# A change to a kernel

A Trainium2 kernel in Tile. Each change is traced through the code before it is run; then its result is given, and at the end why.

## The inputs

From the reference program:

~~~python
D_MODEL = 2048
BATCH = 1
SEQ = 256
DEPTH = 2
RMS_EPS = 1e-5
HEAD_DIM = 64
SWA_Q_HEADS = (D_MODEL // 2) // HEAD_DIM
SWA_GQA_RATIO = 4
SWA_KV_HEADS = SWA_Q_HEADS // SWA_GQA_RATIO
SWA_GROUP = SWA_Q_HEADS // SWA_KV_HEADS
WINDOW = 128
BLOCK = 128
MLSTM_HEADS = 4
MLSTM_V_DIM = (D_MODEL // 2) // MLSTM_HEADS
MLSTM_QK_DIM = MLSTM_V_DIM // 2
MLSTM_CHUNK = 128
GATE_SOFTCAP = 15.0
FOX_HEAD_DIM = 128
FOX_HEADS = D_MODEL // FOX_HEAD_DIM
FOX_BLOCK = 128
FFN_HIDDEN = -(-(8 * D_MODEL) // (3 * 256)) * 256
EVEN_SIZES = (SWA_Q_HEADS * HEAD_DIM, SWA_KV_HEADS * HEAD_DIM, SWA_KV_HEADS * HEAD_DIM,
              MLSTM_HEADS * MLSTM_QK_DIM, MLSTM_HEADS * MLSTM_QK_DIM,
              MLSTM_HEADS * MLSTM_V_DIM, MLSTM_HEADS * MLSTM_V_DIM,
              MLSTM_HEADS, MLSTM_HEADS)
EVEN_IN = sum(EVEN_SIZES)
EVEN_MIX = SWA_Q_HEADS * HEAD_DIM + MLSTM_HEADS * MLSTM_V_DIM
FOX_IN = sum(FOX_SIZES)
FOX_MIX = FOX_HEADS * FOX_HEAD_DIM
def setup_inputs(seed: int = 0) -> dict:
    key = jax.random.key(seed)
    ks = jax.random.split(key, 18)
    f32 = jnp.float32
    n_even = (DEPTH + 1) // 2
    n_odd = DEPTH // 2
    nrm = lambda k, shape, s: s * jax.random.normal(k, shape, f32)
    return {
        'x': nrm(ks[0], (BATCH, SEQ, D_MODEL), 1.0),
        'norm_mix': 1.0 + nrm(ks[1], (DEPTH, D_MODEL), 0.02),
        'norm_ffn': 1.0 + nrm(ks[2], (DEPTH, D_MODEL), 0.02),
        'norm_final': 1.0 + nrm(ks[3], (D_MODEL,), 0.02),
        'w_in_even': nrm(ks[4], (n_even, D_MODEL, EVEN_IN), D_MODEL ** -0.5),
        'w_out_even': nrm(ks[5], (n_even, EVEN_MIX, D_MODEL), EVEN_MIX ** -0.5),
        'swa_sinks': nrm(ks[6], (n_even, SWA_Q_HEADS), 0.5),
        'mlstm_b_i': nrm(ks[7], (n_even, MLSTM_HEADS), 0.1),
        'mlstm_b_f': jax.random.uniform(ks[8], (n_even, MLSTM_HEADS), f32, 3.0, 6.0),
        'mlstm_head_gain': 1.0 + nrm(ks[9], (n_even, MLSTM_HEADS * MLSTM_V_DIM), 0.02),
        'w_in_odd': nrm(ks[10], (n_odd, D_MODEL, FOX_IN), D_MODEL ** -0.5),
        'fox_b_f': jax.random.uniform(ks[11], (n_odd, FOX_HEADS), f32, 1.0, 4.0),
        'w_out_odd': nrm(ks[12], (n_odd, FOX_MIX, D_MODEL), FOX_MIX ** -0.5),
        'w_gate': nrm(ks[13], (DEPTH, D_MODEL, FFN_HIDDEN), D_MODEL ** -0.5),
        'w_up': nrm(ks[14], (DEPTH, D_MODEL, FFN_HIDDEN), D_MODEL ** -0.5),
        'w_down': nrm(ks[15], (DEPTH, FFN_HIDDEN, D_MODEL), FFN_HIDDEN ** -0.5),
    }
def setup_inputs(seed=0):
    import zlib
    import numpy as np
    out = dict(_drawn_inputs(seed))
    spreads = {}
    factors = {'norm_ffn': 2.854,
     'norm_final': 8.649,
     'swa_sinks': 2.866,
     'mlstm_b_i': 64.0,
     'mlstm_head_gain': 6.388}
    for name, (base, spread) in spreads.items():
        noise = np.random.default_rng([zlib.crc32(name.encode()), seed]).standard_normal(out[name].shape)
        drawn = base * np.exp(spread * noise) if base else spread * noise
        out[name] = __import__('jax').numpy.asarray(drawn.astype(out[name].dtype))
    for name, factor in factors.items():
        out[name] = (out[name] * factor).astype(out[name].dtype)
    return out
~~~

## The kernel

This version passes the check below. Parts that the changes do not touch are left out, as marked.

~~~python
from contextlib import ExitStack
import concourse.bass as bass
import concourse.tile as tile
from concourse import mybir
from concourse._compat import with_exitstack
F32 = mybir.dt.float32
BF16 = mybir.dt.bfloat16
F32R = mybir.dt.float32r
U16 = mybir.dt.uint16
AF = mybir.ActivationFunctionType
ALU = mybir.AluOpType
AX = mybir.AxisListType.X
PSUM = bass.MemoryType.PSUM
DRAM = bass.MemoryType.DRAM
P = 128
D = 2048
S = 256
NT = S // P
KT = D // P
FF = 5632
NB = 512
CK = 2
EPS = 1e-5
NEG = -1.0e30
SWA_H, HD, KVH = 16, 64, 4
ML_H, QK, VD = 4, 128, 256
FOX_H, FD = 16, 128
OFF_QS, OFF_KS = 0, 1024
OFF_QM, OFF_KM, OFF_VM, OFF_OM = 1536, 2048, 2560, 3584
CAP = 15.0
FILL = 24
ORDER = ((0, 0), (1, 1), (0, 2), (1, 3), (0, 4), (1, 5), (0, 6), (0, 7))
DOWN = {
    6: ((0, 0), (1, 1), (0, 2), (1, 3), (0, 4), (0, 5)),
    8: ((0, 0), (1, 1), (0, 2), (1, 3), (0, 4), (1, 5), (0, 6), (0, 7)),
}
MID = 6
MID_DOWN = 5
AHEAD = (5, 6)
MIX = ((0, 0), (1, 1), (0, 2), (1, 3), (0, 4), (1, 5), (0, 6), (0, 7))
NX = 3
W_RAWS = 4
LATER = (6, 10, 3, 5)
LATER_DOWN = (5, 6)
RAWS = 4
PARTS = (0, 3, 7, 11)
def mixed_of(order):
    return [p for w, p in order if w]
@with_exitstack
def trunk(
# ... lines 51 to 69 left out
):
    nc = tc.nc
    sp_ = ctx.enter_context(tc.tile_pool(name="split", bufs=1))
    xh = sp_.tile([P, KT, S], F32R, name="xh")
    xl = sp_.tile([P, KT, S], F32R, name="xl")
    mh = sp_.tile([P, KT, S], F32R, name="mh")
    ml = sp_.tile([P, KT, S], F32R, name="ml")
    wp = ctx.enter_context(tc.tile_pool(name="wp", bufs=6))
    wr = ctx.enter_context(tc.tile_pool(name="wr", bufs=4))
    cp = ctx.enter_context(tc.tile_pool(name="cp", bufs=1))
    sm = ctx.enter_context(tc.tile_pool(name="sm", bufs=2))
    fill = ctx.enter_context(tc.tile_pool(name="fill", bufs=1)).tile([P, FILL], F32, name="fill")
    nc.gpsimd.memset(fill[:, 0:8], 0.0)
    pa = ctx.enter_context(tc.tile_pool(name="pa", bufs=4, space=PSUM))
    pm = ctx.enter_context(tc.tile_pool(name="pm", bufs=4, space=PSUM))
    dp = ctx.enter_context(tc.tile_pool(name="dp", bufs=1, space=DRAM))
    warm = cp.tile([P, 1], F32, name="warm")
# ... lines 87 to 89 left out
    gp = early.enter_context(tc.tile_pool(name="gp", bufs=1))
    gn = [gp.tile([2 * KT, P], F32, name=f"gn{i}") for i in range(2)]
    nc.scalar.dma_start(gn[0], norm_mix.rearrange("l (k p) -> (l k) p", p=P))
    def load_raw(w, k0, c0, n, pool=wr, bufs=4):
        raw = pool.tile([P, CK, NB], F32, tag="raw", name="raw", bufs=bufs)
        nc.sync.dma_start(
            raw[:, :, 0:n], w[k0 * P : (k0 + CK) * P, c0 : c0 + n].rearrange("(k p) n -> p k n", p=P)
        )
        return raw
    wi = w_in_even[0]
    h = cp.tile([P, NT, D], F32, name="h")
# ... lines 101 to 106 left out
    ident = cp.tile([P, P], F32, name="ident")
# ... lines 108 to 111 left out
    ones = cp.tile([P, P], F32, name="ones")
    nc.gpsimd.memset(ones, 1.0)
    upper = cp.tile([P, P], F32, name="upper")
# ... lines 115 to 117 left out
    mhalf = cp.tile([P, 8], F32, name="mhalf")
    nc.gpsimd.memset(mhalf, -0.5)
    nc.gpsimd.dma_start(gn[1], norm_ffn.rearrange("l (k p) -> (l k) p", p=P))
    bias_g = cp.tile([P, 8], F32, name="bias_g")
    nc.gpsimd.dma_start(bias_g[:, 0:4], mlstm_b_i[0].partition_broadcast(P))
    nc.gpsimd.dma_start(bias_g[:, 4:8], mlstm_b_f[0].partition_broadcast(P))
    sink = cp.tile([P, SWA_H], F32, name="sink")
    nc.gpsimd.dma_start(sink, swa_sinks[0].partition_broadcast(P))
    bias_f = cp.tile([P, FOX_H], F32, name="bias_f")
    nc.gpsimd.dma_start(bias_f, fox_b_f[0].partition_broadcast(P))
    gT = cp.tile([P, 4 * KT], F32, name="gT")
    def gain_columns(i):
        pg = pm.tile([P, NB], F32, tag="pm", name="pg")
        nc.tensor.transpose(pg[:, 0 : 2 * KT], gn[i], ident[0 : 2 * KT, 0 : 2 * KT])
        nc.vector.tensor_copy(gT[:, 2 * i * KT : 2 * (i + 1) * KT], pg[:, 0 : 2 * KT])
    gain_columns(0)
    latest = [None]
    def load_chunk(w, k0, c0, n):
        raw = ahead.pop(0) if ahead else load_raw(w, k0, c0, n)
        return split_chunk(raw, n)
    def split_chunk(raw, n):
        hi = wp.tile([P, CK, NB], F32R, tag="hi", name="hi")
        lo = wp.tile([P, CK, NB], F32R, tag="lo", name="lo")
        latest[0] = nc.scalar.copy(hi[:, :, 0:n], raw[:, :, 0:n])
        nc.vector.tensor_tensor(
            out=lo[:, :, 0:n], in0=raw[:, :, 0:n], in1=hi[:, :, 0:n].bitcast(F32), op=ALU.subtract
        )
        return hi, lo
    def new_acc():
        return [pa.tile([P, NB], F32, tag="acc", name="acc") for _ in range(NT)]
    later = []
    def run_due(todo, step):
        while todo and todo[0][0] <= step:
            with tc.issue_after(latest[0].ins):
                todo.pop(0)[1]()
    def gemm(acc, lhs, w, c0, n, k_from, k_to, k_all, skew=1, step=0):
        k0 = k_from
        while k0 < k_to:
# ... lines 156 to 170 left out
            k0 += len(chunks) * CK
    def x_of(k):
        return xh[:, k, :], xl[:, k, :]
    def m_of(k):
        return mh[:, k, :], ml[:, k, :]
    def project(w, c0, n):
        acc = new_acc()
        gemm(acc, x_of, w, c0, n, 0, KT, KT)
        return acc
    sums = {}
    def square_sum(key, n):
        if n == 0:
            sums[key] = sm.tile([P, NT, 4], F32, tag="ss", name="ss")
        for t in range(NT):
            junk = sm.tile([P, NB], BF16, tag="junk", name="junk", bufs=1)
            nc.scalar.activation(
                junk, h[:, t, n * NB : (n + 1) * NB], AF.Square, accum_out=sums[key][:, t, n : n + 1]
            )
    def rstd(key):
        tot = sm.tile([P, NT], F32, tag="tot", name="tot")
        nc.vector.reduce_sum(tot, sums[key], axis=AX)
        nc.vector.tensor_scalar(tot, tot, 1.0 / D, EPS, op0=ALU.mult, op1=ALU.add)
        r = sm.tile([P, NT], F32, tag="r", name="r")
        nc.gpsimd.tensor_tensor(out=r, in0=tot, in1=mhalf[:, 0:NT], op=ALU.pow)
        return r
    def whole(hi, lo, pair):
        ks = slice(2 * pair, 2 * pair + 2)
        return lambda full: nc.vector.tensor_tensor(
            out=full, in0=hi[:, ks, :].bitcast(F32), in1=lo[:, ks, :].bitcast(F32), op=ALU.add
        )
    def sums_of(pool, sh, sl, copies, full=None, tags=("tmp", "tmp")):
        if full is None:
            full = pool.tile([P, 2, NT, P], F32, tag=tags[0], name="full")
            copies(full.rearrange("p i t q -> p i (t q)"))
        s = pool.tile([P, 4, P], F32, tag=tags[1], name="s4")
        nc.vector.tensor_tensor(out=s[:, 0, :], in0=full[:, 0, 1, :], in1=full[:, 1, 1, :], op=ALU.add)
        nc.vector.tensor_tensor(out=s[:, 1, :], in0=s[:, 0, :], in1=full[:, 0, 0, :], op=ALU.subtract)
        nc.vector.tensor_tensor(out=s[:, 2, :], in0=full[:, 0, 0, :], in1=full[:, 0, 1, :], op=ALU.subtract)
        nc.vector.tensor_tensor(out=s[:, 3, :], in0=full[:, 1, 0, :], in1=s[:, 1, :], op=ALU.subtract)
        split_plain(sh, sl, s)
    def split_scaled(idx, n, extra=None, joined=None):
        for half in range(2):
            if joined is None:
                pt = pm.tile([P, 2, NT, P], F32, tag="pm", name="pt")
# ... lines 215 to 229 left out
            if extra is not None and pair in mixed_of(ORDER):
                sh, sl, pool = extra
                j = mixed_of(ORDER).index(pair)
                def copies(full):
                    for i in range(2):
                        g = gT[:, idx * KT + 2 * pair + i : idx * KT + 2 * pair + i + 1]
                        nc.scalar.mul(full[:, i, :], pt[:, i, :, :].rearrange("p t q -> p (t q)"), g)
                sums_of(pool, sh[:, j, :, :], sl[:, j, :, :], copies)
    def split_turned(idx, n, flat, turned, extra=None):
        planes = flat.bitcast(U16).rearrange("p (b t n) -> p b t n", b=2, t=NT)
        hu = h[:, :, n * NB : (n + 1) * NB].bitcast(U16).rearrange("p t (n b) -> p t n b", b=2)
        for b in range(2):
            nc.scalar.copy(planes[:, b, :, :], hu[:, :, :, b])
            for t in range(NT):
                nc.sync.dma_start_transpose(turned[:, b, :, t, :], planes[:, b, t, :])
        def join():
            ju = flat.bitcast(U16).rearrange("p (n b) -> p n b", b=2)
            for b in range(2):
                nc.scalar.copy(ju[:, :, b], turned[:, b, :, :, :].rearrange("p k t q -> p (k t q)"))
            split_scaled(idx, n, extra, flat.rearrange("p (k s) -> p k s", k=4))
        return join
    def scrap(fp, n):
        if n % 2 == 0:
            box = fp.tile([P, 4, NB], F32, tag="c", name="box", bufs=1)
            halves = box[:, 0:2, :], box[:, 2:4, :]
        elif n == 3:
            halves = [fp.tile([P, 3, NB], F32, tag=f"sd{i}", name="box", bufs=1)[:, 0:CK, :] for i in range(2)]
        else:
            halves = [fp.tile([P, CK, NB], F32, tag="raw", name="box", bufs=RAWS) for _ in range(2)]
        flat, turned = (a.rearrange("p a n -> p (a n)") for a in halves)
        return flat, turned.bitcast(U16).rearrange("p (b k t q) -> p b k t q", b=2, t=NT, q=P)
    def split_plain(dst_h, dst_l, src):
        nc.scalar.copy(dst_h, src)
        nc.vector.tensor_tensor(out=dst_l, in0=src, in1=dst_h.bitcast(F32), op=ALU.subtract)
    def add_out(acc, n):
        for t in range(NT):
            o = h[:, t, n * NB : (n + 1) * NB]
            nc.vector.tensor_tensor(out=o, in0=acc[t], in1=o, op=ALU.add)
    def transpose_many(dst, srcs):
        m = len(srcs)
        pt = pm.tile([P, 4, P], F32, tag="pm", name="ptm")
        for i, s_ in enumerate(srcs):
            nc.tensor.transpose(pt[:, i, :], s_, ident)
        nc.vector.tensor_copy(dst, pt[:, 0:m, :])
    def attention(sp, q_of, k_of, v_of, dv, scale, bias0, bias1, k_tile, sinks=None, negc=None, s_bufs=2):
        s = sp.tile([P, 4, 3 * P], F32, tag="s", name="s", bufs=s_bufs)
        for b, cols, bias in ((0, P, bias0), (1, S, bias1)):
            pq = [pm.tile([P, 2, cols], F32, tag="pm", name=f"p{b}") for _ in range(2)]
            for j in range(4):
                nc.tensor.matmul(pq[j % 2][:, j // 2, :], q_of(j, b), k_of(j)[:, 0:cols], start=True, stop=True)
            for half in range(2):
                hs = slice(half, 4, 2)
                nc.vector.scalar_tensor_tensor(
                    out=s[:, hs, b * P : b * P + cols],
                    in0=pq[half],
                    scalar=scale,
                    in1=bias[:, hs, :],
                    op0=ALU.mult,
                    op1=ALU.add,
                )
        parts = (slice(0, P), slice(P, 3 * P))
        mx = sm.tile([P, NT, 4], F32, tag="mx", name="mx")
        for b in range(NT):
            nc.vector.reduce_max(mx[:, b, :], s[:, :, parts[b]], axis=AX)
        neg = sm.tile([P, NT, 4], F32, tag="neg", name="neg")
        den = sm.tile([P, NT, 4], F32, tag="den", name="den")
        if sinks is not None:
            sk = sinks[:, None, :].broadcast_to([P, NT, 4])
            nc.vector.tensor_tensor(out=mx, in0=mx, in1=sk, op=ALU.max)
            nc.vector.tensor_scalar(neg, mx, -1.0, None, op0=ALU.mult)
        else:
            nc.vector.tensor_tensor(out=mx, in0=mx, in1=negc, op=ALU.subtract)
            nc.vector.scalar_tensor_tensor(
                out=neg, in0=negc, scalar=-1.0, in1=mx, op0=ALU.mult, op1=ALU.subtract
            )
        for b in range(NT):
# ... lines 306 to 310 left out
        if sinks is not None:
            es = sm.tile([P, NT, 4], F32, tag="es", name="es")
            nc.vector.tensor_tensor(out=es, in0=neg, in1=sk, op=ALU.add)
            nc.scalar.activation(es, es, AF.Exp)
            nc.vector.tensor_tensor(out=den, in0=den, in1=es, op=ALU.add)
        rec = sm.tile([P, NT, 4], F32, tag="rec", name="rec")
        nc.vector.reciprocal(rec, den)
# ... lines 318 to 321 left out
        def rest():
            t0 = sp.tile([P, 4, S], F32, tag="t0", name="t0", bufs=1)
            t1 = sp.tile([P, 4, P], F32, tag="t1", name="t1", bufs=1)
            for half in range(2):
                pt = pm.tile([P, 2, S], F32, tag="pm", name="pp")
                for jj in range(2):
                    j = 2 * half + jj
                    for b in range(NT):
                        nc.tensor.transpose(pt[:, jj, b * P : (b + 1) * P], s[:, j, b * P : (b + 1) * P], ident)
                nc.scalar.copy(t0[:, 2 * half : 2 * half + 2, :], pt)
            pt = pm.tile([P, 4, P], F32, tag="pm", name="pp1")
            for j in range(4):
                nc.tensor.transpose(pt[:, j, :], s[:, j, 2 * P : 3 * P], ident)
            nc.vector.tensor_copy(t1, pt)
            def pv(po, j):
                nc.tensor.matmul(po, v_of(j, 0), t0[:, j, :], start=True, stop=False)
                nc.tensor.matmul(po[:, P : 2 * P], v_of(j, 1), t1[:, j, :], start=False, stop=True)
            per = P // dv
            for q in range(0, 4 // per, 2):
                po = pm.tile([P, 2, S], F32, tag="pm", name="po")
                for i in range(2):
                    for u in range(per):
                        pv(po[u * dv : (u + 1) * dv, i, :], (q + i) * per + u)
                ks = slice(k_tile + q, k_tile + q + 2)
                split_plain(mh[:, ks, :], ml[:, ks, :], po)
        return rest
    def spare_halves():
        return [
            tuple(
                m[:, 8 + 4 * a : 12 + 4 * a, :].rearrange("p k s -> p (k s)").rearrange("p (c n) -> p c n", c=2)
                for m in (mh, ml)
            )
            for a in range(2)
        ]
    def out_proj(w, idx, key, extra):
        last, rest = KT - 4, []
        for n0 in (0, 2):
            accs = [new_acc() for _ in range(2)]
            for i in range(2):
                gemm(accs[i], m_of, w, (n0 + i) * NB, NB, 0, last, KT, step=6 * i)
            for i in range(2):
                gemm(accs[i], m_of, w, (n0 + i) * NB, NB, last, KT, KT, step=6)
                add_out(accs[i], n0 + i)
                (later if n0 == 0 else rest).append(
                    (LATER[n0 + i], split_turned(idx, n0 + i, *scrap(extra[2], n0 + i), extra))
                )
                square_sum(key, n0 + i)
        return rest
    def three(o, ah, al, hi, lo, start, stop):
        nc.tensor.matmul(o, ah, hi, start=start, stop=False)
        nc.tensor.matmul(o, ah, lo, start=False, stop=False)
        nc.tensor.matmul(o, al, hi, start=False, stop=stop)
    def bank(par, name):
        return pm.tile([P, NB], F32, tag="pm", name=name) if par else pa.tile([P, NB], F32, tag="acc", name=name)
    def pair_group(fp, par, lhs, sums, mats, order, todo=(), halves=None):
        plain = [[bank(par, "acc") for _ in range(NT)] for _ in range(2)]
        todo = list(todo)
        prods = None
        kinds = [kind for kind, _ in order]
        t0, t1 = slice(0, P), slice(P, 2 * P)
        for pos, (kind, pair) in enumerate(order):
            k0 = 2 * pair
            if not kind:
                last = pos == len(order) - 1
                walk = [(i, t) for i in range(CK) for t in range(NT)]
                if last:
                    walk.sort(key=lambda it: it[1])
                for m, (w, c0) in enumerate(mats):
                    hi, lo = load_chunk(w, k0, c0, NB)
                    run_due(todo, pos)
                    for i, t in walk:
                        ah, al = lhs(k0 + i)
                        ts = slice(t * P, (t + 1) * P)
                        three(
                            plain[m][t], ah[:, ts], al[:, ts], hi[:, i, :], lo[:, i, :],
                            pos == 0 and i == 0, last and i == CK - 1,
                        )
                continue
            first, last = 1 not in kinds[:pos], 1 not in kinds[pos + 1 :]
            if first:
                prods = [bank(1 - par, "prod") for _ in range(4)]
            ra, rb = (load_raw(w, k0, c0, NB, fp, W_RAWS if halves else RAWS) for w, c0 in mats)
            hg, lg = split_chunk(ra, NB)
            run_due(todo, pos)
            t4 = ra if halves else fp.tile([P, 2, NB], F32, tag="t4", name="t4", bufs=1)
            ta, tb, tc_, td = (
                (ra[:, 0, :], rb[:, 0, :], rb[:, 1, :], ra[:, 1, :])
                if halves
                else (t4[:, 0, :], t4[:, 1, :], ra[:, 0, :], ra[:, 1, :])
            )
            hu = wp.tile([P, CK, NB], F32R, tag="hi", name="hi")
            lu = wp.tile([P, CK, NB], F32R, tag="lo", name="lo")
# ... lines 414 to 419 left out
            for src in (ra, rb) if halves else (t4, ra):
                if halves:
                    hs, ls = halves.pop(0)
                    halves.append((hs, ls))
                else:
                    hs = fp.tile([P, 2, NB], F32R, tag="ht", name="ht")
                    ls = fp.tile([P, 2, NB], F32R, tag="lt", name="lt")
                split_plain(hs, ls, src)
                parts.append((hs, ls))
            where = ((0, 0), (1, 0), (1, 1), (0, 1)) if halves else ((0, 0), (0, 1), (1, 0), (1, 1))
            ht = [parts[a][0][:, b, :] for a, b in where]
            lt = [parts[a][1][:, b, :] for a, b in where]
            sh, sl = sums(pair)
            xa, la = lhs(k0)
            xb, lb = lhs(k0 + 1)
            three(prods[0], xa[:, t0], la[:, t0], hg[:, 0, :], lg[:, 0, :], first, last)
            three(plain[0][0], xb[:, t0], lb[:, t0], hg[:, 1, :], lg[:, 1, :], False, False)
            three(plain[1][0], sh[:, 3, :], sl[:, 3, :], hu[:, 1, :], lu[:, 1, :], False, False)
            three(prods[1], sh[:, 0, :], sl[:, 0, :], ht[0], lt[0], first, last)
            three(prods[2], sh[:, 2, :], sl[:, 2, :], ht[1], lt[1], first, last)
            three(prods[3], sh[:, 1, :], sl[:, 1, :], ht[2], lt[2], first, last)
            three(plain[0][1], xb[:, t1], lb[:, t1], ht[3], lt[3], False, False)
        c = fp.tile([P, 4, NB], F32, tag="c", name="c", bufs=1)
        nc.scalar.copy(c[:, 0, :], prods[0])
        nc.vector.tensor_tensor(out=c[:, 2, :], in0=prods[3], in1=c[:, 0, :], op=ALU.add)
        nc.vector.tensor_tensor(out=c[:, 1, :], in0=prods[2], in1=c[:, 2, :], op=ALU.add)
        nc.vector.tensor_tensor(out=c[:, 3, :], in0=prods[1], in1=c[:, 1, :], op=ALU.add)
        nc.vector.tensor_tensor(out=c[:, 2, :], in0=prods[1], in1=c[:, 2, :], op=ALU.add)
        return plain, c
    def ffn(layer, fp, sx, sd, key, todo, idx_next=None, key_next=None, finish=None):
        r = rstd(key)
        def sums_x(pair):
            j = mixed_of(ORDER).index(pair)
            return sx[0][:, j, :, :], sx[1][:, j, :, :]
        for g0, g1 in zip(PARTS, PARTS[1:]):
            end = g1 == PARTS[-1]
            nk = 4 * (g1 - g0)
            order = DOWN[nk // 2]
            for g in range(g0, g1):
                par = (g1 - 1 - g) % 2
                plain, c = pair_group(
                    fp, par, x_of, sums_x, [(w_gate[layer], g * NB), (w_up[layer], g * NB)], ORDER, todo
                )
                todo = []
                for m in range(2):
                    for t in range(NT):
                        o = c[:, 2 * m + t, :]
                        nc.vector.tensor_tensor(out=o, in0=plain[m][t], in1=o, op=ALU.add)
                for t in range(NT):
                    nc.scalar.activation(c[:, t, :], c[:, t, :], AF.Silu, scale=r[:, t : t + 1])
                for t in range(NT):
                    nc.vector.scalar_tensor_tensor(
                        out=c[:, t, :], in0=c[:, 2 + t, :], scalar=r[:, t : t + 1], in1=c[:, t, :], op0=ALU.mult, op1=ALU.mult
                    )
                if g == g1 - 1 and nk < 16:
                    for half in range(2):
                        pt = bank(par, "pf").rearrange("p (i q) -> p i q", i=2)
                        for i in range(2):
                            cs = (2 * half + i) * P
                            for t in range(NT):
                                nc.tensor.transpose(pt[:, i, t * P : (t + 1) * P], c[:, t, cs : cs + P], ident)
                        pair = 2 * (g - g0) + half
                        k = 2 * pair
                        split_plain(mh[:, k : k + 2, :], ml[:, k : k + 2, :], pt)
                        if pair in mixed_of(order):
                            j = mixed_of(order).index(pair)
                            sums_of(
# ... lines 487 to 491 left out
                turned = [fp.tile([P, 4, NT, P], U16, tag="tmp", name="turned") for _ in range(2)]
                for b in range(2):
                    nc.scalar.copy(flat[:, b, :, :], cu[:, 0:2, :, b])
                    for t in range(NT):
                        nc.sync.dma_start_transpose(turned[b][:, :, t, :], flat[:, b, t, :])
                def join(c=c, turned=turned, g=g, g0=g0, order=order):
                    ct = c[:, 0:2, :].rearrange("p a n -> p (a n)")
                    cb = ct.bitcast(U16).rearrange("p (n b) -> p n b", b=2)
# ... lines 500 to 516 left out
                todo = [(MID if g < g1 - 1 else MID_DOWN, join)]
            def sums_d(pair, order=order):
                j = mixed_of(order).index(pair)
                return sd[0][:, j, :, :], sd[1][:, j, :, :]
            def close(acc, n):
                if not end:
                    add_out(acc, n)
                elif idx_next is None:
                    finish(acc, n, gf)
                else:
                    add_out(acc, n)
                    if n < 1:
                        todo.append((LATER_DOWN[n], split_turned(idx_next, n, *scrap(fp, n))))
                    else:
                        split_scaled(idx_next, n)
                    square_sum(key_next, n)
            gf = None
            wd = w_down[layer][4 * g0 * P : 4 * g1 * P, :]
            for n0 in (0, 2):
# ... lines 536 to 545 left out
                if end and idx_next is None:
                    gf = fp.tile([P, D], F32, tag="c", name="gf", bufs=1)
# ... lines 548 to 554 left out
    def close_layer(layer, w_out, idx, key, **rest):
        with tc.tile_pool(name=f"fp{layer}", bufs=2) as fp:
            nx = len(mixed_of(ORDER))
            nd = max(len(mixed_of(o)) for o in DOWN.values())
            sx = [fp.tile([P, nx, 4, P], F32R, name=f"sx{i}", bufs=1) for i in range(2)]
            todo = out_proj(w_out, idx, key, (*sx, fp))
            sd = [fp.tile([P, nd, 4, P], F32R, tag=f"sd{i}", name=f"sd{i}", bufs=1) for i in range(2)]
            ffn(layer, fp, sx, sd, key, todo, **rest)
# ... lines 563 to 571 left out
    with tc.tile_pool(name="ev", bufs=1) as ev:
        dist = ev.tile([P, S], F32, name="dist")
        nc.gpsimd.iota(dist, pattern=[[-1, S]], base=P, channel_multiplier=1, allow_small_or_imprecise_dtypes=True)
# ... lines 575 to 580 left out
        future = ev.tile([P, P], F32, name="future")
# ... lines 582 to 585 left out
        gain = ev.tile([P, ML_H * VD], F32, name="gain")
        nc.gpsimd.dma_start(gain, mlstm_head_gain[0].partition_broadcast(P))
        def natural(sp, acc, n, name, scale=r):
            t_ = sp.tile([P, NT, n], F32, tag=name, name=name)
            for t in range(NT):
                nc.scalar.mul(t_[:, t, :], acc[t][:, 0:n], scale[:, t : t + 1])
            return t_
        with tc.tile_pool(name="sw", bufs=1) as sw:
            nk = KVH * HD
            kd = sw.tile([P, NT, KVH, 2, HD], F32, name="kd")
            vs = sw.tile([P, NT, nk], F32, name="vs")
# ... lines 597 to 603 left out
            ks = sw.tile([P, KVH, S], F32, name="ks")
# ... lines 605 to 609 left out
            def swa(g, qn):
                qt = sw.tile([P, 2, S], F32, tag="qt", name="qt", bufs=2)
# ... lines 612 to 619 left out
                bias = sw.tile([P, 4, S], F32, tag="alibi", name="bias", bufs=2)
# ... lines 621 to 623 left out
                def half_of(j):
                    return slice((j % 2) * HD, (j % 2 + 1) * HD)
# ... lines 626 to 641 left out
        og = ev.tile([P, NT, ML_H * VD], F32, name="og")
        def gate_out(acc, c0, n):
            for t in range(NT):
                o = og[:, t, c0 : c0 + n]
                nc.scalar.activation(o, acc[t][:, 0:n], AF.Sigmoid, scale=r[:, t : t + 1])
                nc.gpsimd.tensor_tensor(out=o, in0=o, in1=gain[:, c0 : c0 + n], op=ALU.mult)
        acc = project(wi, OFF_OM + 768, 256 + 8)
        gates = ev.tile([P, NT, 8], F32, name="gates")
# ... lines 650 to 654 left out
        nc.scalar.activation(gates, gates, AF.Tanh, scale=1.0 / CAP)
        nc.vector.tensor_scalar(gates, gates, CAP, None, op0=ALU.mult)
        ig = gates[:, :, 0:4]
        nlf = ev.tile([P, NT, 4], F32, name="nlf")
        nc.scalar.activation(nlf, gates[:, :, 4:8], AF.Exp, scale=-1.0)
        nc.scalar.activation(nlf, nlf, AF.Ln, bias=1.0)
        pu = pm.tile([P, NB], F32, tag="pm", name="pu")
# ... lines 662 to 666 left out
        ut = ev.tile([4, 2 * P + 1], F32, name="ut")
        nc.vector.tensor_copy(ut, pu[0:4, 0 : 2 * P + 1])
        mt = ev.tile([4, S], F32, name="mt")
        edge = ev.tile([4, 2], F32, name="edge")
# ... lines 671 to 678 left out
        pn = pm.tile([P, NB], F32, tag="pm", name="pn")
# ... lines 680 to 685 left out
        nat = ev.tile([P, 3, NT, 4], F32, name="nat")
        nc.vector.tensor_copy(nat.rearrange("p a c h -> p (a c h)"), pn[:, 0:24])
        un = ev.tile([P, NT, 4], F32, name="un")
        nc.vector.tensor_tensor(out=un, in0=ig, in1=nat[:, 0, :, :], op=ALU.add)
        ex = ev.tile([P, 4, 4], F32, name="ex")
# ... lines 691 to 694 left out
        sel = ev.tile([4, ML_H, P], F32, name="sel")
# ... lines 696 to 699 left out
        with tc.tile_pool(name="mp", bufs=1) as mp:
            dt_ = mp.tile([P, ML_H, NT, P], F32, name="dt_")
            for g in range(2):
                pb = pm.tile([P, 2, NT, P], F32, tag="pm", name="pb")
# ... lines 704 to 720 left out
            rq = sm.tile([P, NT], F32, tag="rq", name="rq")
            nc.vector.tensor_scalar(rq, r, QK**-0.5, None, op0=ALU.mult)
            qm = natural(mp, project(wi, OFF_QM, NB), NB, "qm", scale=rq)
            qsc = mp.tile([P, ML_H, QK], F32, name="qsc")
# ... lines 725 to 728 left out
            qmt = mp.tile([P, ML_H, S], F32, name="qmt")
            qst = mp.tile([P, ML_H, P], F32, name="qst")
# ... lines 731 to 737 left out
            kmt = mp.tile([P, ML_H, S], F32, name="kmt")
# ... lines 739 to 743 left out
            kw = mp.tile([P, ML_H, QK], F32, name="kw")
# ... lines 745 to 748 left out
            for c in range(NT):
                pq = pm.tile([P, ML_H, P], F32, tag="pm", name="pq")
# ... lines 751 to 754 left out
            ve = mp.tile([P, NT, ML_H, VD + 1], F32, name="ve")
            nc.gpsimd.memset(ve[:, :, :, VD : VD + 1], 1.0)
            ce = mp.tile([P, ML_H, VD + 1], F32, name="ce")
            def mlstm(hh):
                pc = pm.tile([P, NB], F32, tag="pm", name="pc")
                nc.tensor.matmul(pc[:, 0 : VD + 1], kw[:, hh, :], ve[:, 0, hh, :], start=True, stop=True)
                nc.vector.tensor_copy(ce[:, hh, :], pc[:, 0 : VD + 1])
                hv = mp.tile([P, NT, VD], F32, tag="hv", name="hv", bufs=2)
                st = sm.tile([P, 4, NT], F32, tag="st", name="st")
                for c in range(NT):
                    po = pm.tile([P, NB], F32, tag="pm", name="pom")
# ... lines 766 to 775 left out
                    junk = sm.tile([P, NB], BF16, tag="junk", name="junk", bufs=1)
# ... lines 777 to 788 left out
                pt = pm.tile([P, 2, S], F32, tag="pm", name="ptv")
# ... lines 790 to 794 left out
            for g in range(2):
                acc = project(wi, OFF_VM + g * NB, NB)
                for t in range(NT):
                    nc.scalar.mul(
                        ve[:, t, 2 * g : 2 * g + 2, 0:VD],
                        acc[t].rearrange("p (h e) -> p h e", e=VD),
# ... lines 801 to 804 left out
    close_layer(0, w_out_even[0], 2, "f0", idx_next=1, key_next="m1")
    r1 = rstd("m1")
    wi1 = w_in_odd[0]
    with tc.tile_pool(name="od", bufs=1) as od:
        sx = [od.tile([P, NX, 4, P], F32R, name=f"sx{i}") for i in range(2)]
        def nat1(acc, n, name, bufs=1):
            t_ = od.tile([P, NT, n], F32, tag=name, name=name, bufs=bufs)
            for t in range(NT):
                nc.scalar.mul(t_[:, t, :], acc[t][:, 0:n], r1[:, t : t + 1])
            return t_
        VT = 2 * FD
        c_v = 2 * FOX_H * FD
        acc = project(wi1, c_v + 14 * FD, VT + FOX_H)
        fg = od.tile([P, NT, FOX_H], F32, name="fg")
        for t in range(NT):
            nc.vector.scalar_tensor_tensor(
                out=fg[:, t, :],
                in0=acc[t][:, VT : VT + FOX_H],
                scalar=r1[:, t : t + 1],
                in1=bias_f,
                op0=ALU.mult,
                op1=ALU.add,
            )
        vtail = nat1(acc, VT, "vtail")
        v3 = nat1(project(wi1, c_v + 3 * NB, VT), VT, "v3")
        nl = od.tile([P, NT, FOX_H], F32, name="nl")
        nc.scalar.activation(nl, fg, AF.Abs)
        nc.scalar.activation(nl, nl, AF.Exp, scale=-1.0)
        nc.scalar.activation(nl, nl, AF.Ln, bias=1.0)
        nc.vector.scalar_tensor_tensor(out=nl, in0=fg, scalar=0.0, in1=nl, op0=ALU.min, op1=ALU.subtract)
        nc.vector.tensor_scalar(nl, nl, -1.0, None, op0=ALU.mult)
        pc = pm.tile([P, NB], F32, tag="pm", name="pcf")
        nc.tensor.matmul(pc[:, 0:FOX_H], upper, nl[:, 0, :], start=True, stop=True)
        nc.tensor.matmul(pc[:, FOX_H : 2 * FOX_H], ones, nl[:, 0, :], start=True, stop=False)
        nc.tensor.matmul(pc[:, FOX_H : 2 * FOX_H], upper, nl[:, 1, :], start=False, stop=True)
        negc = od.tile([P, NT, FOX_H], F32, name="negc")
        nc.vector.tensor_copy(negc.rearrange("p t h -> p (t h)"), pc[:, 0 : 2 * FOX_H])
        pr = pm.tile([P, NB], F32, tag="pm", name="prf")
        nc.tensor.matmul(pr[0:FOX_H, 0:P], nl[:, 0, :], upper, start=True, stop=True)
        nc.tensor.matmul(pr[0:FOX_H, P:S], nl[:, 0, :], ones, start=True, stop=False)
        nc.tensor.matmul(pr[0:FOX_H, P:S], nl[:, 1, :], upper, start=False, stop=True)
        negct = od.tile([FOX_H, S], F32, name="negct")
        nc.vector.tensor_copy(negct, pr[0:FOX_H, 0:S])
        scratch = dp.tile([FOX_H, S], F32, name="scratch")
        nc.gpsimd.dma_start(scratch, negct)
        def decay(i):
            heads = slice(4 * i, 4 * i + 4)
            cb1 = od.tile([P, 4, S], F32, tag="cb1", name="cb1")
            nc.gpsimd.dma_start(cb1, scratch[heads, :].partition_broadcast(P))
            cb0 = od.tile([P, 4, P], F32, tag="cb0", name="cb0")
            for dst, src in ((cb0, cb1[:, :, 0:P]), (cb1[:, :, P:S], cb1[:, :, P:S])):
                nc.gpsimd.affine_select(
                    out=dst, in_=src, pattern=[[0, 4], [-1, P]], compare_op=ALU.is_ge, fill=NEG, base=0, channel_multiplier=1
                )
            return cb0, cb1
        def turn(src, dst):
            planes = dst.rearrange("p k s -> p (k s)").bitcast(U16).rearrange("p (b t n) -> p b t n", b=2, t=NT)
            turned = src.rearrange("p t n -> p (t n)").bitcast(U16).rearrange("p (b k t q) -> p b k t q", b=2, t=NT, q=P)
            su = src.bitcast(U16).rearrange("p t (n b) -> p t n b", b=2)
            for b in range(2):
                nc.scalar.copy(planes[:, b, :, :], su[:, :, :, b])
            for b in range(2):
                for t in range(NT):
                    nc.sync.dma_start_transpose(turned[:, b, :, t, :], planes[:, b, t, :])
            def join():
                du = dst.rearrange("p k s -> p (k s)").bitcast(U16).rearrange("p (n b) -> p n b", b=2)
                for b in range(2):
                    nc.scalar.copy(du[:, :, b], turned[:, b, :, :, :].rearrange("p k t q -> p (k t q)"))
            return join
        for j, pair in enumerate(mixed_of(MIX)):
            sums_of(od, sx[0][:, j, :, :], sx[1][:, j, :, :], whole(xh, xl, pair), tags=("t0", "t1"))
        def sums_x(pair):
            j = mixed_of(MIX).index(pair)
            return sx[0][:, j, :, :], sx[1][:, j, :, :]
        halves = spare_halves()
        rest = None
        for i in range(4):
            qt = od.tile([P, 4, S], F32, tag="qt", name="qtf")
            kt = od.tile([P, 4, S], F32, tag="kt", name="ktf")
            plain, c = pair_group(
                od, 0, x_of, sums_x, [(wi1, i * NB), (wi1, FOX_H * FD + i * NB)], MIX, halves=halves
            )
            for m in range(2):
                for t in range(NT):
                    o = c[:, 2 * m + t, :]
                    nc.vector.tensor_tensor(out=o, in0=plain[m][t], in1=o, op=ALU.add)
                    nc.scalar.mul(o, o, r1[:, t : t + 1])
            for m, dst in enumerate((qt, kt)):
                if i < 3:
                    later.append((AHEAD[m], turn(c[:, 2 * m : 2 * m + 2, :], dst)))
                    continue
                for g in range(0, 4, 2):
                    transpose_many(
                        dst[:, g : g + 2, :].rearrange("p g (t q) -> p (g t) q", q=P),
                        [c[:, 2 * m + t, (g + u) * FD : (g + u + 1) * FD] for u in range(2) for t in range(NT)],
                    )
            if rest is not None:
                rest()
            cb0, cb1 = decay(i)
            vn = nat1(project(wi1, c_v + i * NB, NB), NB, "vn") if i < 3 else v3
            def v_of(j, b, i=i, vn=vn):
                if i == 3 and j >= 2:
                    return vtail[:, b, (j - 2) * FD : (j - 1) * FD]
                return vn[:, b, j * FD : (j + 1) * FD]
            rest = attention(
                od,
                lambda j, b, qt=qt: qt[:, j, b * P : (b + 1) * P],
                lambda j, kt=kt: kt[:, j, :],
                v_of,
                FD,
                FD**-0.5,
                cb0,
                cb1,
                4 * i,
                negc=negc[:, :, 4 * i : 4 * i + 4],
                s_bufs=1,
            )
        rest()
    ov = out[0].rearrange("(t p) d -> p t d", p=P)
    fs = cp.tile([P, NT, 4], F32, name="fs")
    ft = cp.tile([P, 3, NT], F32, name="ft")
    def finish(acc, n, gf):
        ns = slice(n * NB, (n + 1) * NB)
        for t in range(NT):
            o = h[:, t, ns]
            nc.vector.tensor_tensor(out=o, in0=acc[t], in1=o, op=ALU.add)
            junk = sm.tile([P, NB], BF16, tag="junk", name="junk", bufs=1)
            nc.scalar.activation(junk, o, AF.Square, accum_out=fs[:, t, n : n + 1])
# ... lines 933 to 935 left out
            if n == 2:
                nc.vector.reduce_sum(part, fs[:, t, 0:3], axis=AX)
                nc.vector.tensor_scalar(part, part, 1.0 / D, EPS, op0=ALU.mult, op1=ALU.add)
            if n < 3:
                continue
            nc.vector.tensor_scalar(mean, fs[:, t, 3:4], 1.0 / D, part, op0=ALU.mult, op1=ALU.add)
            nc.gpsimd.tensor_tensor(out=rs, in0=mean, in1=mhalf[:, 0:1], op=ALU.pow)
            nc.scalar.mul(h[:, t, 0 : 2 * NB], h[:, t, 0 : 2 * NB], rs)
            nc.vector.tensor_scalar(h[:, t, 2 * NB : 3 * NB], h[:, t, 2 * NB : 3 * NB], rs, None, op0=ALU.mult)
            nc.vector.scalar_tensor_tensor(out=o, in0=o, scalar=rs, in1=gf[:, ns], op0=ALU.mult, op1=ALU.mult)
# ... lines 946 to 949 left out
_INS = [
# ... lines 951 to 967 left out
_OUTS = [((1, S, D), "float32")]
def kernel(**inputs):
    import numpy as _np
    import concourse.bacc as _bacc
    import concourse.tile as _tile
    from concourse import mybir as _mybir
    from concourse.bass_utils import run_bass_kernel_spmd as _run
    nc = _bacc.Bacc("TRN2", target_bir_lowering=False, num_devices=1, dynamic_dma_scratch_size=2048)
    arrays, args = {}, []
    for name in _INS:
        a = _np.ascontiguousarray(inputs[name])
        arrays[f"in_{name}_dram"] = a
        args.append(
            nc.dram_tensor(f"in_{name}_dram", a.shape, _mybir.dt.from_np(a.dtype), kind="ExternalInput").ap()
        )
    for i, (shape, dtype) in enumerate(_OUTS):
        dt = _mybir.dt.from_np(_np.dtype(dtype))
        args.append(nc.dram_tensor(f"out_{i}_dram", shape, dt, kind="ExternalOutput").ap())
    with _tile.TileContext(nc, schedule_with_timeline_sim=True) as tc:
        trunk(tc, *args)
    r = _run(nc, [arrays], core_ids=[0])
    return r.results[0]["out_0_dram"]
~~~

## The check

Each version is built for the chip and then run in the instruction-level simulator with its race detector on. The run must end, and the outputs must be finite and agree with the reference within bounds. A version can fail by a data race, a semaphore race, a deadlock, NaN or inf, wrong values, a read of memory that it has not written, or a refusal by the build. The simulator fills memory that was never written with NaN and refuses most reads of bytes that still belong to an earlier tile. Tile gives a tile its slot at its first write; tiles of one tag take their slots in the order in which the code first writes them, while other ready work may be reordered; a deadlock over slots is found when the kernel is built. The race detector takes semaphore waits and drains, with what follows from them, as order. Queue order serves between TensorE's matmuls and transposes, except in the row-tile case below; on another engine it does not order a compute instruction's write after an earlier compute instruction's read, whatever the distance. It also counts as data races, when nothing orders them, two engines on one PSUM bank and 32-partition quadrant, reads included; two matmuls from different row tiles of one tiling mode into one bank and quadrant; and two Pool instructions in which different Q7 cores both read or both write the same 16 partitions, the cores being counted from each operand's start partition. A wait on an engine's compute instruction covers its earlier compute instructions. Most reads of SBUF or PSUM bytes last written under another tensor's name are refused, padding included.

## Change 1, to the kernel above

~~~diff
--- before.py
+++ after.py
@@ -38,6 +38,7 @@
 MID_DOWN = 5
 AHEAD = (5, 6)
 MIX = ((0, 0), (1, 1), (0, 2), (1, 3), (0, 4), (1, 5), (0, 6), (0, 7))
+MIX0 = ((0, 0), (0, 1), (0, 2), (1, 3), (0, 4), (1, 5), (0, 6), (0, 7))
 NX = 3
 W_RAWS = 4
 LATER = (6, 10, 3, 5)
@@ -271,7 +272,7 @@
         for i, s_ in enumerate(srcs):
             nc.tensor.transpose(pt[:, i, :], s_, ident)
         nc.vector.tensor_copy(dst, pt[:, 0:m, :])
-    def attention(sp, q_of, k_of, v_of, dv, scale, bias0, bias1, k_tile, sinks=None, negc=None, s_bufs=2):
+    def attention(sp, q_of, k_of, v_of, dv, scale, bias0, bias1, k_tile, sinks=None, negc=None, s_bufs=2, causal=False):
         s = sp.tile([P, 4, 3 * P], F32, tag="s", name="s", bufs=s_bufs)
         for b, cols, bias in ((0, P, bias0), (1, S, bias1)):
             pq = [pm.tile([P, 2, cols], F32, tag="pm", name=f"p{b}") for _ in range(2)]
@@ -286,6 +287,11 @@
                     in1=bias[:, hs, :],
                     op0=ALU.mult,
                     op1=ALU.add,
+                )
+            if causal and b == 0:
+                o = s[:, :, 0:P]
+                nc.gpsimd.affine_select(
+                    out=o, in_=o, pattern=[[0, 4], [-1, P]], compare_op=ALU.is_ge, fill=NEG, base=0, channel_multiplier=1
                 )
         parts = (slice(0, P), slice(P, 3 * P))
         mx = sm.tile([P, NT, 4], F32, tag="mx", name="mx")
@@ -373,14 +379,25 @@
         nc.tensor.matmul(o, al, hi, start=False, stop=stop)
     def bank(par, name):
         return pm.tile([P, NB], F32, tag="pm", name=name) if par else pa.tile([P, NB], F32, tag="acc", name=name)
-    def pair_group(fp, par, lhs, sums, mats, order, todo=(), halves=None):
+    def pair_group(fp, par, lhs, sums, mats, order, todo=(), halves=None, inner=None):
         plain = [[bank(par, "acc") for _ in range(NT)] for _ in range(2)]
         todo = list(todo)
         prods = None
         kinds = [kind for kind, _ in order]
         t0, t1 = slice(0, P), slice(P, 2 * P)
+        def combine(prods):
+            c = fp.tile([P, 4, NB], F32, tag="c", name="c", bufs=1)
+            nc.scalar.copy(c[:, 0, :], prods[0])
+            nc.vector.tensor_tensor(out=c[:, 2, :], in0=prods[3], in1=c[:, 0, :], op=ALU.add)
+            nc.vector.tensor_tensor(out=c[:, 1, :], in0=prods[2], in1=c[:, 2, :], op=ALU.add)
+            nc.vector.tensor_tensor(out=c[:, 3, :], in0=prods[1], in1=c[:, 1, :], op=ALU.add)
+            nc.vector.tensor_tensor(out=c[:, 2, :], in0=prods[1], in1=c[:, 2, :], op=ALU.add)
+            return c
         for pos, (kind, pair) in enumerate(order):
             k0 = 2 * pair
+            if inner is not None and pos == len(order) - 1:
+                c = combine(prods)
+                inner()
             if not kind:
                 last = pos == len(order) - 1
                 walk = [(i, t) for i in range(CK) for t in range(NT)]
@@ -439,12 +456,8 @@
             three(prods[2], sh[:, 2, :], sl[:, 2, :], ht[1], lt[1], first, last)
             three(prods[3], sh[:, 1, :], sl[:, 1, :], ht[2], lt[2], first, last)
             three(plain[0][1], xb[:, t1], lb[:, t1], ht[3], lt[3], False, False)
-        c = fp.tile([P, 4, NB], F32, tag="c", name="c", bufs=1)
-        nc.scalar.copy(c[:, 0, :], prods[0])
-        nc.vector.tensor_tensor(out=c[:, 2, :], in0=prods[3], in1=c[:, 0, :], op=ALU.add)
-        nc.vector.tensor_tensor(out=c[:, 1, :], in0=prods[2], in1=c[:, 2, :], op=ALU.add)
-        nc.vector.tensor_tensor(out=c[:, 3, :], in0=prods[1], in1=c[:, 1, :], op=ALU.add)
-        nc.vector.tensor_tensor(out=c[:, 2, :], in0=prods[1], in1=c[:, 2, :], op=ALU.add)
+        if inner is None:
+            c = combine(prods)
         return plain, c
     def ffn(layer, fp, sx, sd, key, todo, idx_next=None, key_next=None, finish=None):
         r = rstd(key)
@@ -826,7 +839,6 @@
                 op1=ALU.add,
             )
         vtail = nat1(acc, VT, "vtail")
-        v3 = nat1(project(wi1, c_v + 3 * NB, VT), VT, "v3")
         nl = od.tile([P, NT, FOX_H], F32, name="nl")
         nc.scalar.activation(nl, fg, AF.Abs)
         nc.scalar.activation(nl, nl, AF.Exp, scale=-1.0)
@@ -851,8 +863,10 @@
             heads = slice(4 * i, 4 * i + 4)
             cb1 = od.tile([P, 4, S], F32, tag="cb1", name="cb1")
             nc.gpsimd.dma_start(cb1, scratch[heads, :].partition_broadcast(P))
-            cb0 = od.tile([P, 4, P], F32, tag="cb0", name="cb0")
-            for dst, src in ((cb0, cb1[:, :, 0:P]), (cb1[:, :, P:S], cb1[:, :, P:S])):
+            cb0 = cb1[:, :, 0:P]
+            if i == 3:
+                cb0 = od.tile([P, 4, P], F32, tag="c", name="cb0")
+            for dst, src in ((cb0, cb1[:, :, 0:P]), (cb1[:, :, P:S], cb1[:, :, P:S]))[i < 3 :]:
                 nc.gpsimd.affine_select(
                     out=dst, in_=src, pattern=[[0, 4], [-1, P]], compare_op=ALU.is_ge, fill=NEG, base=0, channel_multiplier=1
                 )
@@ -871,24 +885,27 @@
                 for b in range(2):
                     nc.scalar.copy(du[:, :, b], turned[:, b, :, :, :].rearrange("p k t q -> p (k t q)"))
             return join
-        for j, pair in enumerate(mixed_of(MIX)):
-            sums_of(od, sx[0][:, j, :, :], sx[1][:, j, :, :], whole(xh, xl, pair), tags=("t0", "t1"))
+        def sums_of_x(j, pair):
+            return lambda: sums_of(od, sx[0][:, j, :, :], sx[1][:, j, :, :], whole(xh, xl, pair), tags=("t0", "t1"))
+        todo = [(p, sums_of_x(j, pair)) for p, j, pair in [(1, 1, 3), (3, 2, 5), (6, 0, 1)]]
         def sums_x(pair):
             j = mixed_of(MIX).index(pair)
             return sx[0][:, j, :, :], sx[1][:, j, :, :]
         halves = spare_halves()
-        rest = None
-        for i in range(4):
-            qt = od.tile([P, 4, S], F32, tag="qt", name="qtf")
-            kt = od.tile([P, 4, S], F32, tag="kt", name="ktf")
-            plain, c = pair_group(
-                od, 0, x_of, sums_x, [(wi1, i * NB), (wi1, FOX_H * FD + i * NB)], MIX, halves=halves
-            )
+        def pair_nat(c0, c1, todo=(), order=MIX, inner=None):
+            plain, c = pair_group(od, 0, x_of, sums_x, [(wi1, c0), (wi1, c1)], order, todo, halves, inner)
             for m in range(2):
                 for t in range(NT):
                     o = c[:, 2 * m + t, :]
                     nc.vector.tensor_tensor(out=o, in0=plain[m][t], in1=o, op=ALU.add)
-                    nc.scalar.mul(o, o, r1[:, t : t + 1])
+            return c
+        rest, vs = None, []
+        for i in range(4):
+            qt = od.tile([P, 4, S], F32, tag="qt", name="qtf")
+            kt = od.tile([P, 4, S], F32, tag="kt", name="ktf")
+            c = pair_nat(i * NB, FOX_H * FD + i * NB, todo if i == 0 else (), MIX if i else MIX0, rest)
+            for a in range(2 * NT):
+                nc.scalar.mul(c[:, a, :], c[:, a, :], r1[:, a % NT : a % NT + 1])
             for m, dst in enumerate((qt, kt)):
                 if i < 3:
                     later.append((AHEAD[m], turn(c[:, 2 * m : 2 * m + 2, :], dst)))
@@ -898,11 +915,19 @@
                         dst[:, g : g + 2, :].rearrange("p g (t q) -> p (g t) q", q=P),
                         [c[:, 2 * m + t, (g + u) * FD : (g + u + 1) * FD] for u in range(2) for t in range(NT)],
                     )
-            if rest is not None:
-                rest()
             cb0, cb1 = decay(i)
-            vn = nat1(project(wi1, c_v + i * NB, NB), NB, "vn") if i < 3 else v3
-            def v_of(j, b, i=i, vn=vn):
+            if i == 0:
+                todo, later[:] = list(later), []
+                c = pair_nat(c_v, c_v + NB, todo)
+                for m in range(2):
+                    v = od.tile([P, NT, NB], F32, tag="vn", name="vn", bufs=2)
+                    for t in range(NT):
+                        nc.scalar.mul(v[:, t, :], c[:, 2 * m + t, :], r1[:, t : t + 1])
+                    vs.append(v)
+            elif i < 3:
+                n = NB if i == 1 else VT
+                vs.append(nat1(project(wi1, c_v + (i + 1) * NB, n), n, "vn", bufs=2))
+            def v_of(j, b, i=i, vn=vs[i]):
                 if i == 3 and j >= 2:
                     return vtail[:, b, (j - 2) * FD : (j - 1) * FD]
                 return vn[:, b, j * FD : (j + 1) * FD]
@@ -918,6 +943,7 @@
                 4 * i,
                 negc=negc[:, :, 4 * i : 4 * i + 4],
                 s_bufs=1,
+                causal=i < 3,
             )
         rest()
     ov = out[0].rearrange("(t p) d -> p t d", p=P)
@@ -972,7 +998,7 @@
     import concourse.tile as _tile
     from concourse import mybir as _mybir
     from concourse.bass_utils import run_bass_kernel_spmd as _run
-    nc = _bacc.Bacc("TRN2", target_bir_lowering=False, num_devices=1, dynamic_dma_scratch_size=2048)
+    nc = _bacc.Bacc("TRN2", target_bir_lowering=False, num_devices=1, dynamic_dma_scratch_size=4096)
     arrays, args = {}, []
     for name in _INS:
         a = _np.ascontiguousarray(inputs[name])
~~~

### Trace

1. Inventory, in diff order.
 - `MIX0`: a second order in which pair 1 is plain.
 - `attention`: new `causal`; a Pool `affine_select` in place on `s[:, :, 0:P]` after block 0.
 - `pair_group`: new `inner`; `combine` (tag `c`) moves into a function, run before the last position when `inner` is given.
 - `v3` and its projection are removed.
 - `decay`: for i < 3, `cb0` is a view of `cb1`; for i = 3 it is a tile of tag `c`.
 - `sums_of` for x becomes a `todo` list at positions 1, 3 and 6.
 - `pair_nat`: pair group plus adds; r1 scaling moves to its callers; `rest` becomes `inner`.
 - V: blocks 0 and 1 come from a pair group at i = 0; block 2 at i = 1; the first 256 columns of block 3 at i = 2; tag `vn`, two slots.
 - `causal=i < 3`; DMA scratch goes from 2048 to 4096.

2. Are the sums written before use? `mixed_of(MIX)` is [1, 3, 5], so j = 0, 1, 2 means pairs 1, 3, 5. At i = 0, position 1 runs `run_due` and writes j = 1, which position 3 reads. Position 3 runs `run_due` after `split_chunk(ra, NB)` and writes j = 2, which position 5 reads. Position 6 writes j = 0. `MIX0` has `(0, 1)` at position 1, so pair 1 needs no sum in that group; the V group under `MIX` reads j = 0 afterwards. `latest[0]` is set by the split just before each call. Closed by the list `[(1, 1, 3), (3, 2, 5), (6, 0, 1)]`.

3. PSUM flags under `MIX0`. Plain starts at `pos == 0 and i == 0` and stops at position 7. Products start at position 3 (`1 not in kinds[:3]`) and stop at position 5. Each group has its own bank, so no start clears another group's bits.

4. Banks around `inner`. With par = 0, `plain` holds the four `pa` slots and `prods` the four `pm` slots. `rest` needs `pm` for `pp`, `pp1` and `po`. Could it wait for ever? At position 7 the code is `c = combine(prods)` and then `inner()`. `combine` reads all four products, whose last matmuls belong to position 5, so the slots come free without position 7. The plain matmuls of position 7 use only `pa`. No cycle. `c` is defined exactly once on either branch.

5. Does `inner` overwrite scratch in use? `spare_halves` is mh/ml tiles 8 to 15. `rest` of attention 0 writes tiles 0 to 3 during i = 1; attention 1 writes 4 to 7 during i = 2; attention 2 writes 8 to 11 during i = 3. That last write overlaps the first half of the scratch, but it comes at position 7 and the last mixed pair is at 5; its matmul reads are earlier accesses of the same tensors, so Tile orders the writes after them. The last `rest()` follows every group.

6. Tag `c`, one slot. At i = 0 `turn` sends its transposes into the old c, and the joins read it. `todo, later[:] = list(later), []` copies the two joins (5 and 6) before emptying the list. The V group runs them at positions 5 and 6, and its `combine` comes after position 7, so the old tile's last reader precedes the new tile's first write. At i = 1 and 2 the joins stay in `later` for the V `project`; the next `combine` is in the following group. The body of `gemm` is partly left out, but a projection covers eight chunks of CK = 2 at either width. At i = 3 no join is queued: the transposes read c, then `cb0` takes the slot by its `affine_select`, and attention's bias read ends it.

7. `vn`. Slots: vs[0] and vs[1] at i = 0; vs[2] at i = 1 replaces vs[0]; vs[3] at i = 2 replaces vs[1]. The readers of vs[0] are in attention 0's `rest`, emitted inside `pair_nat` at i = 1, before `nat1` writes vs[2]. The same holds for vs[1] at i = 2. vs[3] has 256 columns, heads 12 and 13; for `i == 3 and j >= 2` the code reads `vtail`. The default `vn=vs[i]` always finds an entry. Columns c_v, c_v+512, c_v+1024, c_v+1536 are right, and every V product gets r1 once: `nc.scalar.mul(v...)` for the pair, `nat1` for the others. Q and K are scaled by `r1[:, a % NT ...]`, where plane 2m+t gives t.

8. The mask. For i < 3 the slice `[i < 3 :]` is `[1:]`: only `cb1[:, :, P:S]` is selected, and block 0's bias is unmasked. The new select keeps p - q >= 0 on `s[:, :, 0:P]` and fills NEG, which is what the old bias mask amounted to. For i = 3 both selects run and `causal` is false. Block 0 is therefore masked exactly once. Operands are SBUF at partition 0, so Pool is legal and each core keeps its own partitions. The select comes after both halves' writes to s and before `reduce_max`; Tile puts semaphores on both edges. Block 1 writes columns 128 to 383, disjoint.

9. Other one-slot tags. `t0` and `t1` serve the three sums in group 0 and then `rest`. `s` of attention i+1 is first written after `rest` i was emitted in group i+1. `qt`, `kt` and `cb1` of i+1 are written after attention i's score code. No order is reversed.

10. Space, in bytes per partition. split 65536, wp 49152, wr 16384, cp 18464, fill 96, sm about 1664: 151296. od: sx 12288, qt and kt 8192, c 8192, raw 16384, t0 4096, t1 2048, s 6144, vtail 2048, vn 8192, cb1 4096, small tiles 1408: 73088. od is unchanged, since v3 (2048) and cb0 (2048) pay for the second vn slot. The sum is 224384, and with 4096 of scratch 228480, against 229376 (224 KiB active, as the Trainium skill's SBUF page states).

11. The scratch also counts against the FFN pool. fp: raw 16384, t4 4096, ht and lt 16384, sx 12288, sd 12288, c 8192, tmp 4096: 73728. 151296 + 73728 + 4096 = 229120, which leaves at most 256. Before the change at most 2304 was free. Small tiles of mlstm or ffn in left-out lines could use up what is left. The printed tiles fit; a build refusal remains the main risk.

12. DMA queue. At i = 0 the raw loads of the V group follow the transposes on SP. Those wait for ScalarE plane copies, which wait for group 0's adds. Nothing in that chain waits for V data, so it is acyclic.

13. Weighing. No fault is established in data flow, slots, banks or masking. The riskiest new access is `rest` writing mh tiles 8 to 11 inside group 3, closed by its place at the last position after the mixed pair at 5. The tightest point is SBUF with the larger scratch, where the printed lines fit by at most 256 bytes. The forecast is a pass, with a refusal for space the likeliest alternative.

Verdict before the run: it passes the check (chance of passing: 75 in 100).

### Result

The version passed the check. It also gave the right result on a Trainium2 chip.

## Why change 1 passed

A near version deadlocked:

~~~text
DeadlockException: Deadlock detected!
Tile c_11369 (needed by I-11370, InstTensorCopy from kernel.py::448) is waiting for a slot of tag 'c' (without tag= or offset=, a tile's tag is its name) of pool 'od' (bufs=1); all of that tag's slots are held by c_10946.
Tile acc_11533 (needed by I-11543, InstMatmult from kernel.py::168) is waiting for a slot of tag 'acc' (without tag= or offset=, a tile's tag is its name) of pool 'pa' (bufs=4); all of that tag's slots are held by acc_11058, acc_11059, acc_11060, acc_11061.
[cut]
~~~

From that version to this one (the hunks that bear on the fault; 11 others are left out):

~~~diff
--- before.py
+++ after.py
@@ -832,5 +840,4 @@
             )
         vtail = nat1(acc, VT, "vtail")
-        v3 = nat1(project(wi1, c_v + 3 * NB, VT), VT, "v3")
         nl = od.tile([P, NT, FOX_H], F32, name="nl")
         nc.scalar.activation(nl, fg, AF.Abs)
@@ -912,8 +925,7 @@
                         nc.scalar.mul(v[:, t, :], c[:, 2 * m + t, :], r1[:, t : t + 1])
                     vs.append(v)
-            elif i == 1:
-                vs.append(nat1(project(wi1, c_v + 2 * NB, NB), NB, "vn", bufs=2))
-            else:
-                vs.append(v3)
+            elif i < 3:
+                n = NB if i == 1 else VT
+                vs.append(nat1(project(wi1, c_v + (i + 1) * NB, n), n, "vn", bufs=2))
             def v_of(j, b, i=i, vn=vs[i]):
                 if i == 3 and j >= 2:
~~~

The tightest place is tag `c` of pool `od`, which has `bufs=1`. For i < 3, `turn(c[:, 2 * m : 2 * m + 2, :], dst)` transposes into the old `c`, and its `join` reads that tile. The join is only queued in `later`. Until it has run, traced by a later projection (or, at i = 0, by the V pair group that takes the queue over as `todo`), that `c` cannot be released and the next group's `combine` cannot have the slot.

The near version lacked a projection at i = 2. It projected the first 256 columns of V block 3 early as `v3`, and its branch there was only `vs.append(v3)`. The joins of i = 2 therefore stayed queued past the group of i = 3, to the next `gemm`, in `out_proj`.

The message fits this. `c_11369`, needed by an `InstTensorCopy`, waits for `c_10946`. `acc_11533` waits for four `acc` tiles, likely the `plain` tiles of i = 3, which are freed only by adds that read the new `c`. The joins lie behind that `gemm`'s matmuls. The message names no i; groups 2 and 3 are the likely pair.

The passing version removes `v3` and uses `elif i < 3:` with `n = NB if i == 1 else VT`, so i = 2 also runs `project`, which drains `later` before group 3. The rule, one slot per `bufs=1` tag held until its last reader, comes from the message and the code. Tile found the near version's cycle at build, so no program of it reached a chip.

The trace in hindsight. The forecast was right. Step 6 decided it: "At i = 1 and 2 the joins stay in `later` for the V `project`" is what the near version lacked at i = 2. The trace did not mark the new i = 2 projection as the deadlock guard, and step 13 named the mh tiles 8 to 11 as riskiest.

The sums recount: 151296, 73088, 228480 and 229120, leaving at most 256 bytes.

Step 6 rested on the partly left-out `gemm`, and steps 10 and 11 on taking the scratch as bytes per partition and on the unseen release of `gp`. The result settles that the build had space and that the joins drained; it does not confirm the exact margin.

To carry over. When a change moves or removes a projection whose `gemm` drains a queue of deferred joins, check for each loop trip that something still traces those joins before the next first write to the one-slot tag they read.
